# Output stores at the end of the layer: finer prompt tiles on the sync queue, sample rows issued from the GpSimd queue

A Trainium2 kernel in raw Bass, reviewed for correctness before it was run.

## The reference

~~~python
import jax, jax.numpy as jnp
from jax import lax
import numpy as np
D_MODEL = 2048
BATCH = 1
SEQ = 256
DEPTH = 1
DEC_BATCH = 8
DEC_SEQ = 4
PAST_LEN = 256
PAGE_SIZE = 128
N_HEADS = 16
HEAD_DIM = 64
D_ATTN = N_HEADS * HEAD_DIM
D_CONV = 1024
CONV_W = 3
D_FF = ((8 * D_MODEL // 3 + 255) // 256) * 256
Q_BLOCK = 128
RMS_EPS = 1e-6
ATTN_SCALE = HEAD_DIM ** -0.5
FORGET_BIAS_INIT = 4.0
IN_SIZES = (D_ATTN, D_ATTN, D_ATTN, N_HEADS, D_CONV, D_CONV, D_CONV, D_MODEL, D_MODEL)
N_IN = sum(IN_SIZES)
kernel_name = "fox_shortconv_gated_hybrid_step"
def _rmsnorm(x, g):
    xf = x.astype(jnp.float32)
    y = xf * lax.rsqrt(jnp.mean(xf * xf, axis=-1, keepdims=True) + RMS_EPS)
    return (y * g.astype(jnp.float32)).astype(x.dtype)
def _split_cols(z, sizes):
    offs = np.cumsum(sizes)[:-1].tolist()
    return jnp.split(z, offs, axis=-1)
def _adaln(c, w_ada, b_ada):
    m = jax.nn.silu(c) @ w_ada + b_ada
    return jnp.split(m[:, None, :], 6, axis=-1)
def _mixer_inputs(x, shift, scale, g_pre, w_in, b_f):
    B, T, _ = x.shape
    h = _rmsnorm(x, g_pre) * (1.0 + scale) + shift
    q, k, v, f, u, bg, cg, ga, gb = _split_cols(h @ w_in, IN_SIZES)
    logf = jax.nn.log_sigmoid((f + b_f).astype(jnp.float32))
    heads = lambda t: t.reshape(B, T, N_HEADS, HEAD_DIM)
    return heads(q), heads(k), heads(v), logf, cg * u, bg, ga, gb
def _fox_softmax(s, cum_q, cum_k, mask):
    bias = jnp.swapaxes(cum_q, 1, 2)[..., :, None] - jnp.swapaxes(cum_k, 1, 2)[..., None, :]
    logits = s.astype(jnp.float32) * ATTN_SCALE + bias.astype(jnp.float32)
    logits = jnp.where(mask, logits, -jnp.inf)
    return jax.nn.softmax(logits, axis=-1)
def _prompt_attention(q, k, v, cum):
    B, T, H, Dh = q.shape
    nb = T // Q_BLOCK
    qb = q.reshape(B, nb, Q_BLOCK, H, Dh).swapaxes(0, 1)
    cb = cum.reshape(B, nb, Q_BLOCK, H).swapaxes(0, 1)
    kpos = jnp.arange(T, dtype=jnp.int32)
    pb = kpos.reshape(nb, Q_BLOCK)
    def block(args):
        q_i, c_i, p_i = args
        s = jnp.einsum('bqhd,bkhd->bhqk', q_i, k)
        p = _fox_softmax(s, c_i, cum, kpos[None, :] <= p_i[:, None])
        return jnp.einsum('bhqk,bkhd->bqhd', p.astype(v.dtype), v)
    o = lax.map(block, (qb, cb, pb))
    return o.swapaxes(0, 1).reshape(B, T, H, Dh)
def _sample_attention(q, k_new, v_new, cum_q, cum_all, k_past, v_past):
    P = k_past.shape[1]
    T = q.shape[1]
    s = jnp.concatenate([jnp.einsum('bqhd,bkhd->bhqk', q, k_past),
                         jnp.einsum('bqhd,bkhd->bhqk', q, k_new)], axis=-1)
    qpos = P + jnp.arange(T, dtype=jnp.int32)
    kpos = jnp.arange(P + T, dtype=jnp.int32)
    p = _fox_softmax(s, cum_q, cum_all, kpos[None, :] <= qpos[:, None]).astype(v_new.dtype)
    return (jnp.einsum('bhqk,bkhd->bqhd', p[..., :P], v_past)
            + jnp.einsum('bhqk,bkhd->bqhd', p[..., P:], v_new))
def _conv_causal(zp, w_conv, T):
    y = zp[:, 0:T] * w_conv[0]
    for j in range(1, CONV_W):
        y = y + zp[:, j:j + T] * w_conv[j]
    return y
def _finish(x, o, y_conv, bg, ga, gb, gate1, shift2, scale2, gate2,
            w_oa, w_ob, w_o, g_post1, g_pre2, w_ffn_in, w_ffn_out, g_post2):
    B, T, _ = x.shape
    a = o.reshape(B, T, D_ATTN) @ w_oa
    b = (bg * y_conv) @ w_ob
    m = (jax.nn.sigmoid(ga) * a + jax.nn.sigmoid(gb) * b) @ w_o
    x = x + gate1 * _rmsnorm(m, g_post1)
    h = _rmsnorm(x, g_pre2) * (1.0 + scale2) + shift2
    g, u = jnp.split(h @ w_ffn_in, 2, axis=-1)
    f = (jax.nn.silu(g) * u) @ w_ffn_out
    return x + gate2 * _rmsnorm(f, g_post2)
def setup_inputs(seed: int = 0) -> dict:
    key = jax.random.key(seed)
    ks = jax.random.split(key, 24)
    n_pages = PAST_LEN // PAGE_SIZE
    n_pool = (DEC_BATCH * n_pages * 5) // 4
    nrm = lambda k, shape, s=1.0: jax.random.normal(k, shape, jnp.float32) * s
    page_table = jax.random.permutation(ks[0], n_pool)[:DEC_BATCH * n_pages]
    page_table = page_table.reshape(DEC_BATCH, n_pages).astype(jnp.int32)
    return {
        "x_prompt": nrm(ks[1], (BATCH, SEQ, D_MODEL)),
        "x_sample": nrm(ks[2], (DEC_BATCH, DEC_SEQ, D_MODEL)),
        "cache_k": nrm(ks[3], (DEPTH, n_pool, PAGE_SIZE, N_HEADS, HEAD_DIM)),
        "cache_v": nrm(ks[4], (DEPTH, n_pool, PAGE_SIZE, N_HEADS, HEAD_DIM)),
        "cache_logf": jax.nn.log_sigmoid(FORGET_BIAS_INIT + nrm(ks[5], (DEPTH, n_pool, PAGE_SIZE, N_HEADS), 0.5)),
        "state_conv": nrm(ks[6], (DEPTH, DEC_BATCH, CONV_W - 1, D_CONV)),
        "page_table": page_table,
        "c_prompt": nrm(ks[7], (BATCH, D_MODEL)),
        "c_sample": nrm(ks[8], (DEC_BATCH, D_MODEL)),
        "w_ada": nrm(ks[9], (DEPTH, D_MODEL, 6 * D_MODEL), 0.5 * D_MODEL ** -0.5),
        "b_ada": nrm(ks[10], (DEPTH, 6 * D_MODEL), 0.02),
        "g_pre1": 1.0 + nrm(ks[11], (DEPTH, D_MODEL), 0.02),
        "w_in": nrm(ks[12], (DEPTH, D_MODEL, N_IN), D_MODEL ** -0.5),
        "b_f": FORGET_BIAS_INIT + nrm(ks[13], (DEPTH, N_HEADS), 0.5),
        "w_conv": nrm(ks[14], (DEPTH, CONV_W, D_CONV), CONV_W ** -0.5),
        "w_oa": nrm(ks[15], (DEPTH, D_ATTN, D_MODEL), D_ATTN ** -0.5),
        "w_ob": nrm(ks[16], (DEPTH, D_CONV, D_MODEL), D_CONV ** -0.5),
        "w_o": nrm(ks[17], (DEPTH, D_MODEL, D_MODEL), D_MODEL ** -0.5),
        "g_post1": 1.0 + nrm(ks[18], (DEPTH, D_MODEL), 0.02),
        "g_pre2": 1.0 + nrm(ks[19], (DEPTH, D_MODEL), 0.02),
        "w_ffn_in": nrm(ks[20], (DEPTH, D_MODEL, 2 * D_FF), D_MODEL ** -0.5),
        "w_ffn_out": nrm(ks[21], (DEPTH, D_FF, D_MODEL), D_FF ** -0.5),
        "g_post2": 1.0 + nrm(ks[22], (DEPTH, D_MODEL), 0.02),
    }
def reference(x_prompt, x_sample, cache_k, cache_v, cache_logf, state_conv, page_table,
              c_prompt, c_sample, w_ada, b_ada, g_pre1, w_in, b_f, w_conv, w_oa, w_ob, w_o,
              g_post1, g_pre2, w_ffn_in, w_ffn_out, g_post2):
    n_pages = page_table.shape[1]
    xp, xs = x_prompt, x_sample
    kp_l, vp_l, fp_l, cp_l, ks_l, vs_l, fs_l, cs_l = [], [], [], [], [], [], [], []
    for l in range(DEPTH):
        shared = (w_oa[l], w_ob[l], w_o[l], g_post1[l], g_pre2[l], w_ffn_in[l], w_ffn_out[l], g_post2[l])
        sh1, sc1, gt1, sh2, sc2, gt2 = _adaln(c_prompt, w_ada[l], b_ada[l])
        q, k, v, logf, zc, bg, ga, gb = _mixer_inputs(xp, sh1, sc1, g_pre1[l], w_in[l], b_f[l])
        cum = jnp.cumsum(logf, axis=1)
        o = _prompt_attention(q, k, v, cum)
        T = xp.shape[1]
        y_conv = _conv_causal(jnp.pad(zc, ((0, 0), (CONV_W - 1, 0), (0, 0))), w_conv[l], T)
        xp = _finish(xp, o, y_conv, bg, ga, gb, gt1, sh2, sc2, gt2, *shared)
        kp_l.append(k); vp_l.append(v); fp_l.append(logf); cp_l.append(zc[:, T - (CONV_W - 1):])
        sh1, sc1, gt1, sh2, sc2, gt2 = _adaln(c_sample, w_ada[l], b_ada[l])
        q, k, v, logf, zc, bg, ga, gb = _mixer_inputs(xs, sh1, sc1, g_pre1[l], w_in[l], b_f[l])
        Bd, Ts = xs.shape[:2]
        k_past = cache_k[l][page_table].reshape(Bd, n_pages * PAGE_SIZE, N_HEADS, HEAD_DIM)
        v_past = cache_v[l][page_table].reshape(Bd, n_pages * PAGE_SIZE, N_HEADS, HEAD_DIM)
        f_past = cache_logf[l][page_table].reshape(Bd, n_pages * PAGE_SIZE, N_HEADS)
        P = n_pages * PAGE_SIZE
        cum_all = jnp.cumsum(jnp.concatenate([f_past.astype(jnp.float32), logf], axis=1), axis=1)
        o = _sample_attention(q, k, v, cum_all[:, P:], cum_all, k_past, v_past)
        zp = jnp.concatenate([state_conv[l].astype(zc.dtype), zc], axis=1)
        y_conv = _conv_causal(zp, w_conv[l], Ts)
        xs = _finish(xs, o, y_conv, bg, ga, gb, gt1, sh2, sc2, gt2, *shared)
        ks_l.append(k); vs_l.append(v); fs_l.append(logf); cs_l.append(zp[:, Ts:])
    return (xp, xs,
            jnp.stack(kp_l), jnp.stack(vp_l), jnp.stack(fp_l), jnp.stack(cp_l),
            jnp.stack(ks_l), jnp.stack(vs_l), jnp.stack(fs_l), jnp.stack(cs_l))
_drawn_inputs = setup_inputs
def setup_inputs(seed=0):
    import zlib
    import numpy as np
    out = dict(_drawn_inputs(seed))
    spreads = {}
    factors = {'cache_logf': 8.0, 'g_post1': 8.0, 'g_pre2': 23.221, 'g_post2': 33.091}
    for name, (base, spread) in spreads.items():
        noise = np.random.default_rng([zlib.crc32(name.encode()), seed]).standard_normal(out[name].shape)
        drawn = base * np.exp(spread * noise) if base else spread * noise
        out[name] = __import__('jax').numpy.asarray(drawn.astype(out[name].dtype))
    for name, factor in factors.items():
        out[name] = (out[name] * factor).astype(out[name].dtype)
    return out
~~~

## The kernel before

This version passed the check below.

Parts that the change does not touch are left out, as marked.

~~~python
from contextlib import ExitStack, contextmanager
import numpy as np
import concourse.bass as bass
import concourse.mybir as mybir
from concourse.alu_op_type import AluOpType as ALU
F32 = mybir.dt.float32
F32R = mybir.dt.float32r
I32 = mybir.dt.int32
ACT = mybir.ActivationFunctionType
AX = mybir.AxisListType
P = 128
EPS = 1e-6
MASKED = -1e30
RAW = 4
SPLIT = 2
SK = 4
SN = 512
MT = SN // P
class Own:
    def __init__(self, eng, sem):
        self.eng, self.sem, self.n, self.turn = eng, sem, 0, 0
    def mark(self, ins):
# ... lines 23 to 38 left out
def layer(nc, x_prompt, x_sample, cache_k, cache_v, cache_logf, state_conv, page_table, c_prompt,
          c_sample, w_ada, b_ada, g_pre1, w_in, b_f, w_conv, w_oa, w_ob, w_o, g_post1, g_pre2,
          w_ffn_in, w_ffn_out, g_post2, y_prompt, y_sample, k_prompt, v_prompt, logf_prompt,
          conv_prompt, k_sample, v_sample, logf_sample, conv_sample):
    _, TP, D = x_prompt.shape
    SB, ST, _ = x_sample.shape
    TS = SB * ST
    NT = TP + TS
    _, POOL, PAGE, H, DH = cache_k.shape
    NPG = page_table.shape[1]
    DA = H * DH
    DC = w_conv.shape[2]
    CW = w_conv.shape[1]
    DFF = w_ffn_out.shape[1]
    KT = D // P
    KA = DA // P
    KC = DC // P
    KF = DFF // P
    NC = 1 + SB
    NMOD = 6
    SCALE = DH ** -0.5
    PAST = NPG * PAGE
    assert PAGE == P and NPG == 2 and DH == 64 and TP == 2 * P and CW == 3 and KT == 16
    assert KA == 8 and KC == 8 and NT <= 512 and KF == 11 * SK and SB == 8 and ST == 4
    CQ, CK, CV = 0, DA, 2 * DA
    CF = 3 * DA
    CU = CF + H
    CB, CC = CU + DC, CU + 2 * DC
    CGA = CU + 3 * DC
    CGB = CGA + D
    HALVES = DC // SN
    PER_HALF = 3 * KT // SK
    HALF = SK // 2
    X_DVE = 10
    EARLY = 4
    N_UCB = 0
    N_QKV = N_UCB + EARLY + HALVES * PER_HALF
    N_MIX = N_QKV + HALVES * PER_HALF
    MIXES = D // SN
    PER_MIX = 2 * (KT // SK) + 2 * (KA // SK)
    N_O = N_MIX + MIXES * PER_MIX
    PER_O = KT // SK
# ... lines 81 to 85 left out
    CUT = 6
    ROUNDS = EARLY + CUT * (KT // SK)
    assert N_UCB + ROUNDS == N_QKV
    G_UCB = 0
    G_QKV = G_UCB + ROUNDS
    G_MIX = G_QKV + 3 * HALVES
    G_O = G_MIX + 4 * MIXES
    G_F1 = G_O + MIXES
    G_F2 = G_F1 + 2 * F1S
    G_END = G_F2 + MIXES
    BT = KT - MT
    R_PAGES = N_MIX // RAW
    PAGE_TURNS = SB // 2
    R_MIX = R_PAGES + NPG * PAGE_TURNS
    R_O = R_MIX + MIXES * PER_MIX // RAW
    R_F1 = R_O + MIXES * PER_O // RAW
    R_F2 = R_F1 + F1S * PER_F1 // RAW
    SPARE = 2
    ADA_G = NMOD * D // SN + SPARE
    ADA_FIRST = 2 * D // SN + SPARE
    ADA_AT = (0, 2, 5, 7, 10, 12, 15, 17)
    QKV = HALVES * PER_HALF
    A_B1 = ADA_FIRST
    A_QKV = A_B1 + 1
    ADA_MAIN = A_QKV + len(ADA_AT)
    O_ADA = 3
    ADA_T = ADA_MAIN + O_ADA
    ADA_F = ADA_T + 2
    F_ADA = ADA_G - ADA_F
    assert ADA_FIRST == 2 * SK + SPARE and F_ADA == 2 and (ADA_T - SPARE) * SN == 5 * D
    PIECE = 2
    PIECES = KT // PIECE
    Q_O = 0
    Q_F = Q_O + KT
    M_O = 0
    M_F = M_O + 1
    LAST = KT - 1
    H_HI = KT // PIECE
    ROWS = ([("k", half, b) for half in range(2) for b in range(3)]
            + [("v", 0, 0), ("v", 0, 1), ("v", 1, 0), ("v", 1, 1), ("v", 0, 2), ("v", 1, 2)])
    ROW_BANK = (4, 5, 4, 5, 6, 7, 6, 7, 2, 3, 7, 2)
    KEYS = PAST + TS
    CT = KA // 2
    ctx = ExitStack()
    with ctx:
        def sem(name):
            return ctx.enter_context(nc.semaphore(name))
# ... lines 133 to 151 left out
        cT = place("cT", [P, KT, 32])
        f_s = place("f_s", [P, KT, TS], where=o_c)
        o_sel = at[0]
        sel = place("sel", [H, KA, 2 * ST])
        sel4 = place("sel4", [ST, 4, ST])
        c4 = place("c4", [ST, ST])
        selq = place("selq", [32 + ST, CT, 32])
        cq = place("cq", [H, TS])
        lf = place("lf", [H, NT])
        lfr = place("lfr", [P, 3, H])
# ... lines 162 to 166 left out
        ada_sb = place("ada_sb", [P, SN])
        x_s = place("x_s", [P, KT, TS], where=o_ada)
        o_rstd = at[0]
        rstd = place("rstd", [P, NT])
        sums_s = place("sums_s", [P, SK, TS], where=o_rstd)
        lfc = place("lfc", [P, SB, NPG, H], where=at[0] - -(-4 * NT // 32) * 32)
        raw = [place(f"raw{s}", [P, SK, SN]) for s in range(RAW)]
# ... lines 174 to 180 left out
        R = at[0]
# ... lines 182 to 233 left out
        pick = place("pick", [DH + H, H], F32R, where=w); w += H * 4
        newk = place("newk", [32 + ST, TS], where=w); w += TS * 4
        assert w <= o_qkv, (w, o_qkv)
        w = off_split
# ... lines 238 to 241 left out
        v_rows.append(place("v_rows1", [P, 2, 512], where=w)); w += 2 * 512 * 4
        v_new = place("v_new", [TS, DA], where=w); w += DA * 4
        pT_s = place("pT_s", [P, 3 * P], where=w); w += 3 * P * 4
        pT_p = [place(f"pT_p{j}", [P, 3 * P], where=w + j * 3 * P * 4) for j in range(2)]; w += 6 * P * 4
# ... lines 246 to 277 left out
        sg = place("sg", [P, MT, NT], where=tail)
        y_rows = place("y_rows", [P, 3, D], where=R)
        bank = [ctx.enter_context(nc.psum_tensor(f"bank{b}", [P, 512], F32)) for b in range(8)]
        s_c, s_rows, s_bf, s_x, s_wf, s_table, s_lfc = (sem(n) for n in (
# ... lines 282 to 318 left out
        mix_half = sem("mix_half")
        y_ps, y_out, f_gated, s_yout = sem("y_ps"), sem("y_out"), sem("f_gated"), sem("yout_done")
        x1_ps, x1_rows = sem("x1_ps"), sem("x1_rows")
        xs_done, sums_done = sem("xs_done"), sem("sums_done")
        Y_TILES = 1 + 2 * MIXES
        Y_BANKS = ((4, 5), (0, 1), (2, 3), (6, 7))
# ... lines 325 to 329 left out
        def early_cols(v):
            return slice(v % 2 * (SN // 2), (v % 2 + 1) * (SN // 2))
        def x_copied(kt):
            return (bank_turn, kt + 1) if kt < X_DVE else (x_act, kt - X_DVE + 1)
# ... lines 334 to 340 left out
        def row_tile(n):
            name, half, b = ROWS[n]
            at_ = slice(512 * half, 512 * half + 512)
            if name == "k":
                return k_rows[0:min(P, NT - b * P), b, at_]
            return v_rows[half][:, b, :] if b < 2 else v_new[:, at_]
        def copy_row(eng, copy, n):
            dst = row_tile(n)
            eng.wait_ge(rowT_ps, n + 1)
            copy(dst, bank[ROW_BANK[n]][0:dst.shape[0], :]).then_inc((rowT_a, rowT_d)[n % 2], 1)
        def y_tile(n):
            if n == 0:
                return y_rows[:, 2, 0:SN]
            c, b = (n - 1) // 2, (n - 1) % 2
            return y_rows[:, b, SN * c:SN * c + SN]
        def sample_out(e):
            rows = slice(DH * e, DH * e + DH)
            src = bank[6][rows, :].rearrange("p (r c x) -> p c r x", r=2, x=32)
            return rows, src[:, 0:CT, :, ST * e:ST * e + ST]
# ... lines 360 to 363 left out
        def _(sp):
# ... lines 365 to 382 left out
            def load_rounds(n0, n1):
                for n in range(n0, n1):
                    c, k0, kn = round_of(n)
                    cols = slice(round_cols[c], round_cols[c] + SN)
                    if kn == SK:
                        load_w(N_UCB + n, n % RAW, wv_in[k0 // SK, :, :, cols])
                    else:
                        sp.wait_ge(raw_turn, N_UCB + n + 1)
                        sp.dma_start(raw[n % RAW][:, 0:kn, :],
                                     wv_early[k0 // kn, :, :, cols]).then_inc(raw_full[n % RAW], 16)
            for b in range(2):
                sp.dma_start(x_rows[:, b, :], x_prompt[0, b * P:b * P + P, :]).then_inc(s_x, 16)
            sp.dma_start(x_rows[0:TS, 2, :], x_sample.rearrange("s t n -> (s t) n")).then_inc(s_x, 16)
            load_first(0)
            load_rounds(0, 1)
# ... lines 398 to 421 left out
                    ga = A_QKV + ADA_AT.index(u - 1)
                    for q in range(SK):
                        load_ada(SK * ga + q, q, wv_ada[q, :, :, (ga - SPARE) * SN:(ga - SPARE + 1) * SN])
            sp.wait_ge(s_table, 16)
            def load_mix(i, t):
                if t in (0, 2):
                    sp.wait_ge(sK_ps, 4 * (SB - 1 + t // 2))
                if t in (1, 3):
                    sp.wait_ge(page_used, SB - 1 + t // 2)
                if t < 4:
                    src = wv_in[t, :, :, bass.ds(CGA + i * SN, SN)]
                elif t < 6:
                    src = wv_oa[t - 4, :, :, bass.ds(i * SN, SN)]
                elif t < 10:
                    src = wv_in[t - 6, :, :, bass.ds(CGB + i * SN, SN)]
                else:
                    src = wv_ob[t - 10, :, :, bass.ds(i * SN, SN)]
                if t == 0 and isinstance(i, int):
                    sp.wait_ge(raw_turn, N_MIX + 1)
                    sp.dma_start(raw[0][:, 0:HALF, :], src[:, 0:HALF, :]).then_inc(mix_half, 16)
                    sp.dma_start(raw[0][:, HALF:SK, :], src[:, HALF:SK, :]).then_inc(raw_full[0], 16)
                elif t in (4, 10):
                    sp.wait_ge(raw_turn, N_MIX + PER_MIX * i + t + 1)
                    sp.sem_inc(own_sp, 1)
                    sp.dma_start(raw[t % RAW][:, :, :], src).then_inc(raw_full[t % RAW], 16)
                else:
                    load_w(N_MIX + PER_MIX * i + t, t % RAW, src)
            def load_pages(s, kv):
                slot = 2 * (s % 2) + kv
                pages = [sp.value_load(table[0:1, s * NPG + pg:s * NPG + pg + 1], min_val=0, max_val=POOL - 1)
                         for pg in range(NPG)]
                if s < 2:
                    sp.wait_ge(raw_turn, N_MIX + slot + 1)
                elif kv == 0:
                    sp.wait_ge(sK_ps, 4 * (s - 1))
                else:
                    sp.wait_ge(page_used, s - 1)
                for pg, r in enumerate(pages):
                    sp.dma_start(raw[slot][:, 2 * pg:2 * pg + 2, :].rearrange("p a n -> p (a n)"),
                                 (cache_k, cache_v)[kv][0, bass.ds(r, 1), :, :, :].rearrange("a p h d -> p (a h d)")
                                 ).then_inc(raw_full[slot], 16)
            for s in range(2):
                load_pages(s, 0)
                load_pages(s, 1)
            load_pages(2, 0)
            for s in range(2, SB - 1):
                load_pages(s + 1, 0)
                load_pages(s, 1)
            load_mix(0, 0)
            load_pages(SB - 1, 1)
            for t in range(1, PER_MIX):
                load_mix(0, t)
            with sp.Fori(1, MIXES) as i:
                for t in range(PER_MIX):
                    load_mix(i, t)
            def load_o(i):
                for t in range(PER_O):
                    load_w(N_O + PER_O * i + t, t, wv_o[t, :, :, bass.ds(i * SN, SN)])
            def load_group(ga, ring):
                for q in range(SK):
                    load_ada(SK * ga + q, q, wv_ada[q, :, :, bass.ds((ga - SPARE) * SN, SN)], ring)
            with sp.Fori(0, O_ADA) as i:
                load_o(i)
                sp.wait_ge(mm_turn, MT * (SPLIT + N_O))
                sp.wait_ge(m_done, MIXES + 1)
                load_group(ADA_MAIN + i, ada_o)
            load_o(O_ADA)
            load_group(ADA_T, ada_o)
            def load_t(q):
                sp.dma_start(ada_t[q][:, :, :],
                             wv_ada[q, :, :, (ADA_T + 1 - SPARE) * SN:(ADA_T + 2 - SPARE) * SN]).then_inc(ada_t_full[q], 16)
            sp.wait_ge(act_hi, H_HI + 2 + 4)
            sp.wait_ge(act_lo, 6 + 4)
            for q in range(2):
                load_t(q)
            def load_f1(i, ga=None, first=False):
                for t in range(PER_F1):
                    part, k = (t % 2, t // 2) if first else (t // 4, t % 4)
                    col = part * DFF + i * SN
                    load_w(N_F1 + PER_F1 * i + t, t % RAW, wv_f1[k, :, :, bass.ds(col, SN)])
                    if first and t == 3:
                        sp.wait_ge(mm_turn, MT * (SPLIT + N_F1))
                        for q in range(2, SK):
                            load_t(q)
                    if ga is not None and t == (7 if first else 2):
                        load_group(ga, ada_o)
            load_f1(0, ADA_F, True)
            sp.wait_ge(mm_turn, MT * (SPLIT + N_F1))
            load_f1(1)
            load_f1(2, ADA_F + 1)
            with sp.Fori(1 + F_ADA, F1S) as i:
                load_f1(i)
            for t in range(2 * PER_F2):
                g = t // (KF // SK)
                load_w(N_F2 + t, t % RAW, wv_f2[t % (KF // SK), :, :, g * SN:g * SN + SN])
            sp.wait_ge(y_out, 1)
            for a in range(SK):
                sp.dma_start(y_sample.rearrange("s t (c a n) -> a (s t) c n", a=SK, n=P)[a],
                             y_tile(0)[TS * a:TS * a + TS, :].rearrange("t (c n) -> t c n", n=P)).then_inc(s_yout, 16)
            for c in range(4):
                sp.wait_ge(y_out, 2 * c + 3)
                cols = slice(SN * c, SN * c + SN)
                sp.dma_start(y_prompt[0].rearrange("(b p) n -> p b n", p=P)[:, :, cols], y_rows[:, 0:2, cols]).then_inc(s_yout, 16)
            sp.wait_ge(s_yout, 16 * (SK + 4))
        @block.tensor
        def _(pe):
            def product(n, first, last, G, kt0, hi, lo, buf, between=None, inside=None, tiles=SK, banks=0):
                pe.wait_ge(raw_turn, RAW + n + 1)
                for mt in range(MT):
                    if mt == 2 and between is not None:
                        ada_transpose(between)
                    if inside is not None:
                        inside(mt)
                    if first and G is not None:
                        pe.wait_ge(bank_turn, BT + MT * G + mt + 1)
                    cols = slice(mt * P, mt * P + P)
                    for a in range(tiles):
                        acc, kt = bank[banks + mt][:, 0:NT], kt0 + a
                        pe.matmul(acc, w_hi[buf][:, a, cols], lo[:, kt, :], start=first and a == 0, stop=False)
                        pe.matmul(acc, w_hi[buf][:, a, cols], hi[:, kt, :], start=False, stop=False)
                        mm = pe.matmul(acc, w_lo[buf][:, a, cols], hi[:, kt, :], start=False,
                                       stop=last and a == tiles - 1)
                    mm.then_inc(mm_turn, 1)
            def ada_slot(q, use, ring=ada, full=ada_full, cols=slice(0, SN)):
                pe.wait_ge(full[q], 16 * use)
                for a in range(SK):
                    mm = pe.matmul(bank[4][32 * a:32 * a + 32, 0:cols.stop - cols.start], cT[:, SK * q + a, :],
                                   ring[q % len(ring)][:, a, cols],
                                   start=q == 0, stop=q == SK - 1, tile_position=(0, 32 * a))
                mm.then_inc(ada_turn, 1)
            def ada_transpose(g, tiles=MT):
                pe.wait_ge(ada_copied, g + 2)
                pe.wait_ge(ada_mods, g + 1)
                for m in range(tiles):
                    mm = pe.transpose(bank[5][:, m * P:m * P + P], ada_sb[:, m * P:m * P + P], ident[:, :])
                mm.then_inc(ada_T, 1)
            pe.sem_inc(mm_turn, MT * SPLIT)
            pe.sem_inc(ada_turn, RAW)
            pe.sem_inc(ada_T, 1)
            def keep_warm(times, out=bank[6]):
                for _ in range(times):
                    pe.matmul(out[:, 0:TP], ones[:, 0:P], ones[:, 0:TP], start=True, stop=True)
            pe.wait_ge(consts, 1)
            keep_warm(7)
            pe.wait_ge(s_c, 32)
            for kt in range(KT):
                mm = pe.transpose(bank[6][:, NC * kt:NC * (kt + 1)], c_rows[:, kt * P:kt * P + P], ident[0:NC, 0:NC])
            mm.then_inc(cT_ps, 1)
            def turn_rows_in():
                pe.wait_ge(s_rows, 16 * 7)
                nv, nb = 4 * KT + CW * KC, NMOD * KT
                pe.transpose(bank[5][:, 0:nv], vec_rows[:, :], ident[0:nv, 0:nv])
                pe.transpose(bank[5][:, P:P + nb], b_rows[:, :], ident[0:nb, 0:nb])
                for kt in range(KC):
                    mm = pe.transpose(bank[5][:, 2 * P + 2 * SB * kt:2 * P + 2 * SB * (kt + 1)],
                                      st_rows[:, kt * P:kt * P + P], ident[0:2 * SB, 0:2 * SB])
                mm.then_inc(rows_ps, 1)
            def turn_x(kt):
                pe.wait_ge(s_x, 48)
                if kt >= 4:
                    pe.wait_ge(*x_copied(kt - 4))
                for b in range(3):
                    rows = min(P, NT - b * P)
                    mm = pe.transpose(bank[kt % 4][:, b * P:b * P + rows], x_rows[0:rows, b, kt * P:kt * P + P],
                                      ident[0:rows, 0:rows])
                mm.then_inc(x_ps, 1)
            def ada_group(g, ring=ada, late=0):
                pe.wait_ge(ada_copied, g + 1)
                for q in range(SK):
                    ada_slot(q, g + 1 - SPARE - late, ring)
            def round_product(n, between=None, inside=None):
                c, k0, kn = round_of(n)
                if n < EARLY:
                    pe.wait_ge(early_lo, 1)
                else:
                    pe.wait_ge(act_lo, k0 // SK + 1)
                product(N_UCB + n, True, True, G_UCB + n, k0, a_hi, a_lo, n % SPLIT, between, inside, kn)
            def early_slot(q, v):
                ada_slot(q, v // 2 + 1, full=(ada_full, ada_right)[v % 2], cols=early_cols(v))
            pe.wait_ge(cT_ready, 1)
            pe.wait_ge(ada_copied, 1)
            keep_warm(4)
            for kt in range(X_DVE):
                turn_x(kt)
            turn_rows_in()
            for q in range(SK):
                early_slot(q, 0)
            pe.wait_ge(diag_done, 1)
            for b in range(3):
                rows = min(P, NT - b * P)
                mm = pe.matmul(bank[7][:, b * P:b * P + rows], ones[0:rows, 0:P], diag[0:rows, b, 0:rows],
                               start=True, stop=True)
            mm.then_inc(diag_ps, 1)
            pe.wait_ge(vec_ready, 1)
            ada_transpose(0, HALF)
            for kt in range(X_DVE, X_DVE + 4):
                turn_x(kt)
            pe.wait_ge(ada_copied, 2)
            for q in range(SK):
# ... lines 621 to 783 left out
            def scores(s):
# ... lines 785 to 792 left out
                for j in range(2):
                    rows = slice(DH * j, DH * j + DH)
                    pe.matmul(bank[j][:, 0:P], qT[rows, s, 0:P], kT[rows, s, 0:P], start=False, stop=True,
                              tile_position=(DH * j, 0), skip_group_check=True)
                for j in range(2):
                    rows = slice(DH * j, DH * j + DH)
                    pe.matmul(bank[j][:, P:3 * P], qT[rows, s, P:TP], kT[rows, s, 0:TP], start=False, stop=True,
                              tile_position=(DH * j, 0), skip_group_check=True).then_inc(S_ps, 1)
# ... lines 801 to 834 left out
            def turn_s(s):
# ... lines 836 to 840 left out
                for pg in range(2):
                    pe.transpose(bank[4][:, pg * P:pg * P + P], s_s[:, pg * P:pg * P + P], ident[:, :])
                pe.transpose(bank[4][0:TS, PAST:PAST + P], s_s[:, PAST:KEYS], ident[:, :]).then_inc(sP_ps, 1)
            def sample_values(s):
                if s < 0:
# ... lines 846 to 851 left out
                for blk in range(3):
                    for c in range(CT):
                        acc, cols = bank[5][32 * c:32 * c + 32, 0:TP], slice(blk * P + 32 * c, blk * P + 32 * c + 32)
                        if blk < 2:
                            lhs, rhs = pT_s[:, cols], pages[:, 2 * blk + c // 2, c % 2 * TP:c % 2 * TP + TP]
                        else:
                            lhs, rhs = pT_s[0:TS, cols], v_new[:, TP * c:TP * c + TP]
                        mm = pe.matmul(acc, lhs, rhs, start=blk == 0, stop=blk == 2, tile_position=(0, 32 * c),
                                       skip_group_check=True)
# ... lines 861 to 974 left out
            def first_f1():
# ... lines 976 to 981 left out
                for h in range(2):
# ... lines 983 to 986 left out
                    for mt in range(MT):
                        if h == 0:
                            pe.wait_ge(bank_turn, BT + MT * G_F1 + mt + 1)
                        elif mt == 1:
                            ada_transpose(ADA_T + 1)
                        acc, cols = bank[mt][:, 0:NT], slice(mt * P, mt * P + P)
                        for a in (PIECE * h, PIECE * h + 1):
                            pe.matmul(acc, w_hi[0][:, a, cols], a_lo[:, a, :], start=a == 0, stop=False)
                            pe.matmul(acc, w_hi[0][:, a, cols], a_hi[:, a, :], start=False, stop=False)
                            mm = pe.matmul(acc, w_lo[0][:, a, cols], a_hi[:, a, :], start=False, stop=False)
                        if h == 1:
                            mm.then_inc(mm_turn, 1)
# ... lines 999 to 1029 left out
            pe.wait_ge(xs_done, 1)
            for n in range(Y_TILES):
                if n == 1:
                    pe.wait_ge(bank_turn, BT + MT * (G_END + 1))
# ... lines 1034 to 1038 left out
                if n == 0:
                    pe.wait_ge(sqr_done, MT + 2 * LAST)
                    pe.wait_ge(sq_done, Q_F + KT)
                    for b in range(2):
                        at_ = slice(b * P, b * P + P)
                        pe.matmul(bank[7][:, b:b + 1], sqr[:, at_], ones[:, 0:1], start=True, stop=False)
                        pe.matmul(bank[7][:, b:b + 1], sq4[:, MT - 1, at_], ones[:, 0:1], start=False, stop=True)
# ... lines 1046 to 1048 left out
                if n >= 4:
                    pe.wait_ge(y_out, n - 3)
                turn_out(n, f_T, f_s, 1).then_inc(y_ps, 1)
        @block.scalar
        def _(act):
# ... lines 1054 to 1075 left out
            nc.scalar.preload_act_table_set("natural_log_exp_and_others")
            def copy_ada(g, cols=SN):
                act.wait_ge(ada_turn, RAW + SK * g + SK)
                act.wait_ge(ada_T, g + 1)
                nc.scalar.copy(ada_sb[:, 0:cols], bank[4][:, 0:cols]).then_inc(ada_copied, 1)
            def split_act(src, kt, dst, kd, tiles=SK):
                nc.scalar.copy(dst[:, kd:kd + tiles, :], src[:, bass.ds(kt, tiles), :]).then_inc(act_hi, 1)
# ... lines 1083 to 1250 left out
            def copy_pT_s(s):
# ... lines 1252 to 1256 left out
                nc.scalar.copy(pT_s[:, 0:PAST], bank[4][:, 0:PAST])
                nc.scalar.copy(pT_s[0:TS, PAST:PAST + P], bank[4][0:TS, PAST:PAST + P]).then_inc(sP_out, 1)
            def copy_o_s(s):
                if s < 0:
# ... lines 1261 to 1452 left out
            def copy_x1(n):
                act.wait_ge(x1_ps, n + 1)
                nc.scalar.copy(y_tile(n), bank[Y_BANKS[n % 4][0]][:, :]).then_inc(x1_rows, 1)
            copy_x1(0)
            act.wait_ge(ms_done, 5)
            own.mark(nc.scalar.activation(roots[:, 0:3], small[:, 12:15], ACT.Ln))
            own.wait()
            nc.scalar.activation(roots[:, 0:3], roots[:, 0:3], ACT.Exp, scale=-0.5).then_inc(root_done, 1)
            for n in range(1, Y_TILES):
                copy_x1(n)
        @block.vector
        def _(dve):
# ... lines 1465 to 1546 left out
            def prepare_scale(visit, c, a0=0, a1=SK):
# ... lines 1548 to 1554 left out
                v = xn[c % 2][:, a0:a1, TP:NT]
                own.mark(tt(v, xT[:, k0:k1, TP:NT], rstd[:, TP:NT].unsqueeze(1).broadcast_to([P, a1 - a0, TS]),
                            ALU.mult))
                own.wait()
# ... lines 1559 to 1737 left out
            def copy_sums():
# ... lines 1739 to 1757 left out
                for s in range(SB):
                    at_ = slice(PAST + ST * s, PAST + ST * s + ST)
                    own.mark(nc.vector.tensor_copy(bias_s[:, s, at_], bank[7][:, at_]))
                own.wait()
# ... lines 1762 to 1929 left out
            def cross_sum(c, left, right, total):
                k = slice(SK * c, SK * c + SK)
                own.mark(tt(sq4[:, :, :], left[:, k, :], right[:, k, :], ALU.mult))
                own.wait()
# ... lines 1934 to 2126 left out
            dve.wait_ge(sqr_done, MT + 2 * LAST)
            sums = [v[:, TP:NT].unsqueeze(1).broadcast_to([P, SK, TS]) for v in (sqr, sq4[:, MT - 1, :])]
            tt(sums_s[:, :, :], sums[0], sums[1], ALU.add).then_inc(sums_done, 1)
            gate_f(MIXES - 1).then_inc(f_gated, 1)
# ... lines 2131 to 2135 left out
            own.wait()
            own.mark(tt(roots[:, 3:6], roots[:, 3:6], roots[:, 0:3], ALU.mult))
            own.wait()
            own.mark(ts(roots[:, 3:6], roots[:, 3:6], -0.5, 1.5, ALU.mult, ALU.add))
            own.wait()
            own.mark(tt(roots[:, 6:9], roots[:, 3:6], roots[:, 0:3], ALU.mult))
            own.wait()
            for n in range(Y_TILES):
                y, b = y_tile(n), (n - 1) % 2 if n else 2
                dve.wait_ge(x1_rows, n + 1)
                dve.wait_ge(y_ps, n + 1)
                stt(y, bank[Y_BANKS[n % 4][1]][:, :], roots[:, 6 + b:7 + b], y, ALU.mult, ALU.add).then_inc(y_out, 1)
        @block.gpsimd
        def _(pool):
            own = Own(pool, own_pool)
            g = nc.gpsimd
            own.mark(g.memset(ident[:, :], 0.0))
            own.mark(g.memset(ones[:, :], 1.0))
            own.mark(g.memset(mask_q[:, :], 0.0))
            own.mark(g.memset(sel[:, :, :], 0.0))
            own.mark(g.memset(selq[:, :, :], 0.0))
            own.mark(g.memset(sel4[:, :, :], 0.0))
            own.mark(g.memset(c4[:, :], 0.0))
            own.wait()
            g.affine_select(out=ident[:, :], in_=ident[:, :], compare_op=ALU.not_equal, fill=1.0, base=0,
                            pattern=[[-1, P]], channel_multiplier=1).then_inc(consts, 1)
            g.affine_select(out=mask_q[:, P:TP], in_=mask_q[:, P:TP], compare_op=ALU.is_ge, fill=MASKED, base=0,
                            pattern=[[-1, P]], channel_multiplier=1).then_inc(consts, 1)
            for par in range(2):
                part = sel[:, :, ST * par:ST * par + ST]
                own.mark(g.affine_select(out=part, in_=part, compare_op=ALU.not_equal, fill=1.0, base=-par,
                                         pattern=[[-2, KA], [0, ST]], channel_multiplier=1))
            own.mark(g.affine_select(out=sel4[:, :, :], in_=sel4[:, :, :], compare_op=ALU.not_equal, fill=1.0, base=0,
                                     pattern=[[0, 4], [-1, ST]], channel_multiplier=1))
            own.mark(g.affine_select(out=c4[:, :], in_=c4[:, :], compare_op=ALU.is_ge, fill=MASKED, base=0,
                                     pattern=[[-1, ST]], channel_multiplier=1))
            own.wait()
            own.mark(g.tensor_copy(selq[0:H, :, 0:4 * ST], sel[:, :, :].rearrange("h (c r) x -> h c (r x)", r=2)))
            g.tensor_copy(selq[32:32 + ST, :, 0:4 * ST], sel4[:, :, :].rearrange("u a t -> u (a t)").unsqueeze(1)
                          .broadcast_to([ST, CT, 4 * ST])).then_inc(pool_sel, 1)
            pool.wait_ge(x_upd, 4)
            pool.wait_ge(s_table, 16)
            pages = lfc[:, :, :, :].rearrange("p s g h -> p (s g) h")
            with pool.Fori(0, SB * NPG) as n:
                r = pool.value_load(table[0:1, bass.ds(n, 1)], min_val=0, max_val=POOL - 1)
                pool.dma_start(pages[:, bass.ds(n, 1), :].rearrange("p a h -> p (a h)"),
                               cache_logf[0, bass.ds(r, 1), :, :].rearrange("a p h -> p (a h)")).then_inc(s_lfc, 16)
            pool.wait_ge(z_out, 1)
            pool.dma_start(conv_prompt[0, 0, :, :], z_rows[0:2, :]).then_inc(s_zout, 16)
            pool.dma_start(conv_sample[0].rearrange("s t n -> (s t) n"), z_rows[2:2 + 2 * SB, :]).then_inc(s_zout, 16)
            pool.wait_ge(lfr_done, 1)
            for b in range(2):
                pool.dma_start(logf_prompt[0, 0, b * P:b * P + P, :], lfr[:, b, :]).then_inc(s_out, 16)
            pool.dma_start(logf_sample[0].rearrange("s t h -> (s t) h"), lfr[0:TS, 2, :]).then_inc(s_out, 16)
            pool.wait_ge(pool_sel, 1)
            pool.wait_ge(ada_turn, RAW + SK * ADA_MAIN)
            own.mark(g.memset(bias_s[:, :, PAST:KEYS], MASKED))
            own.mark(g.memset(newk[:, :], 0.0))
            pool.wait_ge(s_zout, 32)
            for j in range(2):
                own.mark(g.memset(suf[j][:, :, :, 1, :], 0.0))
            own.wait()
            g.tensor_copy(newk[32:32 + ST, :].rearrange("u (s t) -> u s t", s=SB),
                          c4[:, :].unsqueeze(1).broadcast_to([ST, SB, ST])).then_inc(fixed, 1)
            pool.wait_ge(fixed, 1)
            own.mark(g.memset(upto[:, :], 1.0))
            own.mark(g.memset(after[:, :], 1.0))
            own.wait()
            own.mark(g.affine_select(out=upto[:, 0:P], in_=upto[:, 0:P], compare_op=ALU.is_ge, fill=0.0, base=0,
                                     pattern=[[1, P]], channel_multiplier=-1))
            g.affine_select(out=after[:, :], in_=after[:, :], compare_op=ALU.is_gt, fill=0.0, base=0,
                            pattern=[[-1, P]], channel_multiplier=1).then_inc(sums_ready, 1)
            own.mark(g.memset(q_bd[:, :, :], 0.0))
            own.wait()
            def samples_q(s):
                if s > 0:
                    pool.wait_ge(sS_ps, s)
                for e in range(2):
                    rows = slice(DH * e, DH * e + DH)
                    dst = q_bd[rows, :, :].rearrange("p c (r x) -> p c r x", r=2)[:, :, :, ST * e:ST * e + ST]
                    ins = g.tensor_copy(dst, sample_cols(qT, rows, s))
                ins.then_inc(sQ, 1)
            pool.wait_ge(bank_turn, BT + MT * (G_QKV + 5))
            samples_q(0)
            pool.wait_ge(rowT_a, 3)
            pool.wait_ge(rowT_d, 3)
            pool.dma_start(k_prompt[0, 0].rearrange("(b p) h d -> p b (h d)", p=P), k_rows[:, 0:2, :]).then_inc(s_kout, 16)
            pool.dma_start(k_sample[0].rearrange("s t h d -> (s t) (h d)"), k_rows[0:TS, 2, :]).then_inc(s_kout, 16)
            samples_q(1)
            pool.wait_ge(rowT_a, 6)
            pool.wait_ge(rowT_d, 6)
            for half in range(2):
                pool.dma_start(v_prompt[0, 0].rearrange("(b p) h d -> p b (h d)", p=P)[:, :, 512 * half:512 * half + 512],
                               v_rows[half][:, :, :]).then_inc(s_out, 16)
            pool.dma_start(v_sample[0].rearrange("s t h d -> (s t) (h d)"), v_new[:, :]).then_inc(s_out, 16)
            for s in range(2, SB):
                samples_q(s)
            pool.wait_ge(x1_done, PIECES)
            pool.wait_ge(ada_T, ADA_G + 1)
            g.tensor_copy(x_s[:, :, :], xT[:, :, TP:NT]).then_inc(xs_done, 1)
            pool.wait_ge(s_out, 16 * 6)
            pool.wait_ge(s_kout, 32)
            pool.wait_ge(s_zout, 32)
_INS = ["x_prompt", "x_sample", "cache_k", "cache_v", "cache_logf", "state_conv", "page_table", "c_prompt",
        "c_sample", "w_ada", "b_ada", "g_pre1", "w_in", "b_f", "w_conv", "w_oa", "w_ob", "w_o", "g_post1",
        "g_pre2", "w_ffn_in", "w_ffn_out", "g_post2"]
def kernel(**inputs):
    from concourse import bacc
    from concourse.bass_utils import run_bass_kernel_spmd
    nc = bacc.Bacc("TRN2", target_bir_lowering=False, num_devices=1)
    arrays, args = {}, []
    for name in _INS:
        a = np.ascontiguousarray(inputs[name])
        arrays[f"in_{name}"] = a
        args.append(nc.dram_tensor(f"in_{name}", a.shape, mybir.dt.from_np(a.dtype), kind="ExternalInput").ap())
    B, T, D = arrays["in_x_prompt"].shape
    SB, ST, _ = arrays["in_x_sample"].shape
    L, _, _, H, DH = arrays["in_cache_k"].shape
    _, _, CP, DC = arrays["in_state_conv"].shape
    outs = [(B, T, D), (SB, ST, D), (L, B, T, H, DH), (L, B, T, H, DH), (L, B, T, H), (L, B, CP, DC),
            (L, SB, ST, H, DH), (L, SB, ST, H, DH), (L, SB, ST, H), (L, SB, CP, DC)]
    for i, shape in enumerate(outs):
        args.append(nc.dram_tensor(f"out_{i}", shape, F32, kind="ExternalOutput").ap())
    layer(nc, *args)
    r = run_bass_kernel_spmd(nc, [arrays], core_ids=[0])
    return tuple(r.results[0][f"out_{i}"] for i in range(len(outs)))
~~~

## The change

The final stores are spread over two issuing engines, so that the sync engine no longer spends issue time on the four sample stores. GpSimd takes the `y_sample` stores, while the sync engine stores `y_prompt` one [128, 512] tile at a time, each as soon as its `y_out` count is reached, instead of waiting for both row blocks of a column group. The shared semaphore `s_yout` still counts every store, and the sync engine waits for the full total before the kernel ends.

~~~diff
--- before.py
+++ after.py
@@ -513,17 +513,13 @@
                 load_f1(i)
             for t in range(2 * PER_F2):
                 g = t // (KF // SK)
                 load_w(N_F2 + t, t % RAW, wv_f2[t % (KF // SK), :, :, g * SN:g * SN + SN])
-            sp.wait_ge(y_out, 1)
-            for a in range(SK):
-                sp.dma_start(y_sample.rearrange("s t (c a n) -> a (s t) c n", a=SK, n=P)[a],
-                             y_tile(0)[TS * a:TS * a + TS, :].rearrange("t (c n) -> t c n", n=P)).then_inc(s_yout, 16)
-            for c in range(4):
-                sp.wait_ge(y_out, 2 * c + 3)
-                cols = slice(SN * c, SN * c + SN)
-                sp.dma_start(y_prompt[0].rearrange("(b p) n -> p b n", p=P)[:, :, cols], y_rows[:, 0:2, cols]).then_inc(s_yout, 16)
-            sp.wait_ge(s_yout, 16 * (SK + 4))
+            for n in range(1, Y_TILES):
+                c, b = (n - 1) // 2, (n - 1) % 2
+                sp.wait_ge(y_out, n + 1)
+                sp.dma_start(y_prompt[0, b * P:b * P + P, SN * c:SN * c + SN], y_tile(n)).then_inc(s_yout, 16)
+            sp.wait_ge(s_yout, 16 * (SK + Y_TILES - 1))
         @block.tensor
         def _(pe):
             def product(n, first, last, G, kt0, hi, lo, buf, between=None, inside=None, tiles=SK, banks=0):
                 pe.wait_ge(raw_turn, RAW + n + 1)
@@ -2227,8 +2223,12 @@
             for half in range(2):
                 pool.dma_start(v_prompt[0, 0].rearrange("(b p) h d -> p b (h d)", p=P)[:, :, 512 * half:512 * half + 512],
                                v_rows[half][:, :, :]).then_inc(s_out, 16)
             pool.dma_start(v_sample[0].rearrange("s t h d -> (s t) (h d)"), v_new[:, :]).then_inc(s_out, 16)
+            pool.wait_ge(y_out, 1)
+            for a in range(SK):
+                pool.dma_start(y_sample.rearrange("s t (c a n) -> a (s t) c n", a=SK, n=P)[a],
+                               y_tile(0)[TS * a:TS * a + TS, :].rearrange("t (c n) -> t c n", n=P)).then_inc(s_yout, 16)
             for s in range(2, SB):
                 samples_q(s)
             pool.wait_ge(x1_done, PIECES)
             pool.wait_ge(ada_T, ADA_G + 1)
~~~

## The check

The check is the build for the chip, then a run in the instruction-level simulator with its race detector on. The run must end, and the outputs must be finite and agree with the reference within bounds. The ways it can end:

A. it passes
B. a data race: two accesses to the same memory (SBUF, PSUM or DRAM) that nothing orders, a PSUM bank conflict among them
C. a semaphore race: a wait that different increments can meet, or an increment or clear that is not ordered with a wait and can change what the wait sees
D. deadlock or hang: instructions wait on each other for ever, whether the build finds the cycle, the simulator stops, or the run times out
E. NaN or inf turns up in an output or on the way
F. wrong values: finite, but they differ from the reference by more than the check allows
G. a read of memory that was never written or still holds another tile's data, or an access out of bounds
H. the build refuses the kernel: no space, an operand or instruction that the hardware rules do not allow, or a check of the builder such as low-precision accumulation
I. the chip stops the program with an error

## The review, before the run

**Order within GpSimd's program (highest risk).** The new block opens with `pool.wait_ge(y_out, 1)`. It stands after the `v_sample` store and before `for s in range(2, SB): samples_q(s)`. GpSimd runs its stream in order, so nothing below that wait happens until `y_out` reaches 1.

The first increment of `y_out` comes from VectorE's last loop at n = 0: `stt(y, bank[...]...).then_inc(y_out, 1)`. In the code shown this is the only writer of `y_out`. It stands behind `dve.wait_ge(y_ps, n + 1)`.

`y_ps` is raised by TensorE in `turn_out(n, f_T, f_s, 1).then_inc(y_ps, 1)`. TensorE enters that loop only after `pe.wait_ge(xs_done, 1)`.

`xs_done` is raised by `g.tensor_copy(x_s[:, :, :], xT[:, :, TP:NT]).then_inc(xs_done, 1)`. That instruction is in GpSimd's stream, below the new wait. The cycle is therefore GpSimd on `y_out`, VectorE on `y_ps`, TensorE on `xs_done`, and back to GpSimd. No initial value breaks it: the lines shown give no starting increment to `y_out` or `xs_done`, and both waits ask for 1.

**An earlier stop on the same path.** `samples_q(2)` to `samples_q(7)` also lie below the wait. Each rewrites `q_bd` and raises `sQ`. Only `samples_q(0)` and `samples_q(1)` run before it, so `sQ` stays at 2 of 8.

TensorE's sample scores for s = 2 need the third count; that wait is in left-out lines, but `sQ` has no other visible purpose. The sync engine's `sp.wait_ge(sK_ps, 4 * (s - 1))` page loads would then stop too. The final tile depends on all eight samples' attention, so the run probably stalls there, long before the `xs_done` wait. The visible `xs_done` cycle suffices even without this.

**Counts of `s_yout`.** `Y_TILES = 1 + 2 * 4 = 9`. GpSimd issues SK = 4 stores and the sync engine 8, so the total is 12 * 16 = 192. The wait is `16 * (SK + Y_TILES - 1)` = 192. Two queues share the semaphore, but only the full total is waited for, so no partial count can be mistaken. The count adds up.

**Prompt stores.** For n = 1..8, `c, b = (n - 1) // 2, (n - 1) % 2` matches `y_tile`. `sp.wait_ge(y_out, n + 1)` is the count after VectorE finishes tile n, since it writes tiles in order 0..8. Source and destination are both [128, 512] F32. The 8 stores cover 2 row blocks by 4 column groups exactly once. This is safe.

**Sample stores.** The access patterns are unchanged: 32 rows per `a` (TS = 32), four column groups of 128. There is no transpose, so issuing from GpSimd is allowed. `y_tile(0)` is `y_rows[:, 2, 0:SN]`, apart from the prompt tiles in blocks 0 and 1, and `y_out` ≥ 1 orders the store after its writer.

**End of the program.** GpSimd does not wait on `s_yout`, but the sync engine waits for all 12 stores. This is sufficient.

**Races, numerics, uninitialised reads.** The arithmetic and buffer placement are unchanged. The only new accesses are DMA reads of finished tiles, each behind a `y_out` wait.

**Build.** A wait placed too early is legal to emit. Slices and dtypes agree, so no refusal is expected. The stall should show when the simulator finds every engine waiting.

The place deserving the least trust is `pool.wait_ge(y_out, 1)` above the `samples_q` loop and the `xs_done` copy. After `xs_done`, the same block would not have closed this cycle.

Chances: A 1%, B 1%, C 1%, D 95%, E 0%, F 0%, G 1%, H 1%, I 0%.

Forecast: D

## The result

The version deadlocked.

~~~text
DeadlockException: Deadlock detected!
simulate(): machine quiescent with 7 timeline(s) still parked — deadlock:
  core 0 I-11706: parked on DeviceAcquire { device: Engine { engine: Activation, component: WAIT_STAGE }, role: OTHER, parts: DeviceParts { mask: 65535, mode: 0 } }
  core 0 I-11706: parked on SemWait { wait: SyncWait { sync_type: semaphore, id: 207, ant_name: Some("sS_max"), wait_mode: sem_ge_imm, wait_value: Some(3), wait_reg: None }, receive_overhead_ns: 8 }
  core 0 I-11708: parked on DeviceAcquire { device: Engine { engine: Activation, component: WAIT_STAGE }, role: OTHER, parts: DeviceParts { mask: 65535, mode: 0 } }
  core 0 I-13850: parked on SemWait { wait: SyncWait { sync_type: semaphore, id: 206, ant_name: Some("sS_ps"), wait_mode: sem_ge_imm, wait_value: Some(3), wait_reg: None }, receive_overhead_ns: 11 }
  core 0 I-15248: parked on SemWait { wait: SyncWait { sync_type: semaphore, id: 219, ant_name: Some("y_out"), wait_mode: sem_ge_imm, wait_value: Some(1), wait_reg: None }, receive_overhead_ns: 8 }
  core 0 I-15326: parked on SemWait { wait: SyncWait { sync_type: semaphore, id: 216, ant_name: Some("page_used"), wait_mode: sem_ge_imm, wait_value: Some(2), wait_reg: None }, receive_overhead_ns: 0 }
  core 0 I-4844: parked on SemWait { wait: SyncWait { sync_type: semaphore, id: 205, ant_name: Some("sQ"), wait_mode: sem_ge_imm, wait_value: Some(3), wait_reg: None }, receive_overhead_ns: 12 }
  Core 0: DVE waits for PE, PE waits for PL, PL waits for DVE.
  The program has branches, so an instruction said to be still to come may never run.
  Core 0: DVE is stuck at I-13850 (EventSemaphore, just before kernel.py:1841): sS_ps (Sem206) is 2 and must be >= 3. PE I-4852 (Matmult, kernel.py:828) would add 1, but comes 8 instructions after I-4844, where PE is stuck; 5 more instructions would add to it.
  Core 0: PE is stuck at I-4844 (EventSemaphore, just before kernel.py:828): sQ (Sem205) is 2 and must be >= 3. PL I-15254 (TensorCopy, kernel.py:2212) would add 1, but comes 5 instructions after I-15248, where PL is stuck; 5 more instructions would add to it.
  Core 0: PL is stuck at I-15248 (DMACopy, kernel.py:2229): y_out (Sem219) is 0 and must be >= 1. DVE I-15119 (TensorScalarPtr, kernel.py:2143) would add 1, but comes 704 instructions after I-13850, where DVE is stuck; 8 more instructions would add to it.
[cut]
~~~

## The repair

A later version passed the same check. Against the failing version:

~~~diff
--- before.py
+++ after.py
@@ -312,18 +312,19 @@
             "rowT_ps", "rowT_a", "rowT_d", "suf_ps", "suf_done", "sufT_ps", "sufT_done"))
         S_ps, S_max, S_exp, S_norm, PT_ps, PT_out, O_ps, O_hi, O_lo = (
             sem(n) for n in ("S_ps", "S_max", "S_exp", "S_norm", "PT_ps", "PT_out", "O_ps", "O_hi", "O_lo"))
         sK_ps, sK_a, sK_d, sK_new, sQ, sS_ps, sS_max, sS_exp, sS_norm, sP_ps, sP_out, sO_sb, sOT, sO_hi, sO_lo = (
             sem(n) for n in ("sK_ps", "sK_a", "sK_d", "sK_new", "sQ", "sS_ps", "sS_max", "sS_exp", "sS_norm",
                              "sP_ps", "sP_out", "sO_sb", "sOT", "sO_hi", "sO_lo"))
         page_used = sem("page_used")
         mix_half = sem("mix_half")
         y_ps, y_out, f_gated, s_yout = sem("y_ps"), sem("y_out"), sem("f_gated"), sem("yout_done")
+        s_ysout = sem("ysout_done")
         x1_ps, x1_rows = sem("x1_ps"), sem("x1_rows")
         xs_done, sums_done = sem("xs_done"), sem("sums_done")
         Y_TILES = 1 + 2 * MIXES
         Y_BANKS = ((4, 5), (0, 1), (2, 3), (6, 7))
         own_act, own_dve, own_pool, own_sp = sem("own_act"), sem("own_dve"), sem("own_pool"), sem("own_sp")
         def slots(w):
             return w[0].rearrange("(q a p) n -> q p a n", a=SK, p=P)
         wv_ada, wv_in, wv_oa, wv_ob, wv_o, wv_f1, wv_f2 = map(
             slots, (w_ada, w_in, w_oa, w_ob, w_o, w_ffn_in, w_ffn_out))
@@ -512,19 +513,19 @@
             with sp.Fori(1 + F_ADA, F1S) as i:
                 load_f1(i)
             for t in range(2 * PER_F2):
                 g = t // (KF // SK)
                 load_w(N_F2 + t, t % RAW, wv_f2[t % (KF // SK), :, :, g * SN:g * SN + SN])
             for n in range(1, Y_TILES):
                 c, b = (n - 1) // 2, (n - 1) % 2
                 sp.wait_ge(y_out, n + 1)
                 sp.dma_start(y_prompt[0, b * P:b * P + P, SN * c:SN * c + SN], y_tile(n)).then_inc(s_yout, 16)
-            sp.wait_ge(s_yout, 16 * (SK + Y_TILES - 1))
+            sp.wait_ge(s_yout, 16 * (Y_TILES - 1))
         @block.tensor
         def _(pe):
             def product(n, first, last, G, kt0, hi, lo, buf, between=None, inside=None, tiles=SK, banks=0):
                 pe.wait_ge(raw_turn, RAW + n + 1)
                 for mt in range(MT):
                     if mt == 2 and between is not None:
                         ada_transpose(between)
                     if inside is not None:
                         inside(mt)
@@ -2218,27 +2219,28 @@
             pool.dma_start(k_prompt[0, 0].rearrange("(b p) h d -> p b (h d)", p=P), k_rows[:, 0:2, :]).then_inc(s_kout, 16)
             pool.dma_start(k_sample[0].rearrange("s t h d -> (s t) (h d)"), k_rows[0:TS, 2, :]).then_inc(s_kout, 16)
             samples_q(1)
             pool.wait_ge(rowT_a, 6)
             pool.wait_ge(rowT_d, 6)
             for half in range(2):
                 pool.dma_start(v_prompt[0, 0].rearrange("(b p) h d -> p b (h d)", p=P)[:, :, 512 * half:512 * half + 512],
                                v_rows[half][:, :, :]).then_inc(s_out, 16)
             pool.dma_start(v_sample[0].rearrange("s t h d -> (s t) (h d)"), v_new[:, :]).then_inc(s_out, 16)
-            pool.wait_ge(y_out, 1)
-            for a in range(SK):
-                pool.dma_start(y_sample.rearrange("s t (c a n) -> a (s t) c n", a=SK, n=P)[a],
-                               y_tile(0)[TS * a:TS * a + TS, :].rearrange("t (c n) -> t c n", n=P)).then_inc(s_yout, 16)
             for s in range(2, SB):
                 samples_q(s)
             pool.wait_ge(x1_done, PIECES)
             pool.wait_ge(ada_T, ADA_G + 1)
             g.tensor_copy(x_s[:, :, :], xT[:, :, TP:NT]).then_inc(xs_done, 1)
+            pool.wait_ge(y_out, 1)
+            for a in range(SK):
+                pool.dma_start(y_sample.rearrange("s t (c a n) -> a (s t) c n", a=SK, n=P)[a],
+                               y_tile(0)[TS * a:TS * a + TS, :].rearrange("t (c n) -> t c n", n=P)).then_inc(s_ysout, 16)
+            pool.wait_ge(s_ysout, 16 * SK)
             pool.wait_ge(s_out, 16 * 6)
             pool.wait_ge(s_kout, 32)
             pool.wait_ge(s_zout, 32)
 _INS = ["x_prompt", "x_sample", "cache_k", "cache_v", "cache_logf", "state_conv", "page_table", "c_prompt",
         "c_sample", "w_ada", "b_ada", "g_pre1", "w_in", "b_f", "w_conv", "w_oa", "w_ob", "w_o", "g_post1",
         "g_pre2", "w_ffn_in", "w_ffn_out", "g_post2"]
 def kernel(**inputs):
     from concourse import bacc
     from concourse.bass_utils import run_bass_kernel_spmd
~~~

## Which parts matter

Each of these was run through the same check:

- only the part of the repair at lines 321 to 321 (from `x1_ps, x1_rows = sem("x1_ps"), sem("x1_rows")`) of the failing version: deadlocked, as before
- only the part of the repair at lines 521 to 521 (from `sp.wait_ge(s_yout, 16 * (SK + Y_TILES - 1))`) of the failing version: deadlocked, as before
- only the part of the repair at lines 2227 to 2230 (from `pool.wait_ge(y_out, 1)`) of the failing version: deadlocked, as before
- the repair without its part at lines 521 to 521 (from `sp.wait_ge(s_yout, 16 * (SK + Y_TILES - 1))`) of the failing version: deadlocked, as before
- the repair without its part at lines 2227 to 2230 (from `pool.wait_ge(y_out, 1)`) of the failing version: deadlocked, as before
- the repair without its part at lines 2236 to 2236 (from `pool.wait_ge(s_out, 16 * 6)`) of the failing version: produced NaN or inf ("output 0 (1, 256, 2048): relative error 2.304e-06 (under 2e-2 is asked for); farthest at (0, 172, 383): -27.45358657836914 for -27.453336715698242 / output 1 (8, 4, 2048): relative error nan (under 2e-2 is asked for); farthest at (0, 0, 0): nan for 23.394367218017578; 65536 of 65536 elements are not finite / output 2 (1, 1, 256, 16, 64): relative error 6.216e-07 (under 2e-2 is asked for); farthest at (0, 0, 66, 3, 61): 3.39306378364563 for 3.393068313598633")

## Why

**The fault.** The change puts `pool.wait_ge(y_out, 1)` and the four `y_sample` stores into GpSimd's stream between the `v_sample` store and `for s in range(2, SB): samples_q(s)`. The wait therefore stands above six calls of `samples_q`, and above the copy that raises `xs_done`. A GpSimd instruction below the wait cannot run until `y_out` is 1.

**The order of events.** `samples_q(0)` and `samples_q(1)` stand above the wait and bring `sQ` to 2. GpSimd then stops. The tool places it at "I-15248 (DMACopy, kernel.py:2229): y_out (Sem219) is 0 and must be >= 1".

The next increment of `sQ` is I-15254, 5 instructions below, with "5 more" after it. That is 1 + 5 = 6, the six trips s = 2 to 7, so I-15254 belongs to s = 2.

In TensorE's stream the wait for `sQ` >= 3 (I-4844) stands 8 instructions above I-4852, which would raise `sS_ps` to 3. In VectorE's stream the wait for `sS_ps` >= 3 (I-13850) stands 704 instructions above I-15119, the first `stt(...).then_inc(y_out, 1)`. One plus "8 more" gives the 9 trips of `Y_TILES`.

So GpSimd waits for VectorE, VectorE for TensorE, and TensorE for GpSimd. The parked waits on `sS_max` and `page_used` stand outside the cycle that the tool names; the lines that raise those two semaphores are left out.

A second cycle lies behind the first. TensorE stands at `pe.wait_ge(xs_done, 1)` above the transposes that raise `y_ps`, VectorE needs `y_ps` for its first `y_out`, and the `xs_done` copy is also below GpSimd's wait. By the code, a place between the `samples_q` loop and that copy would hang as well (not run).

**What the repair does.** It removes lines 2227 to 2230 and puts the block below the `xs_done` copy, before line 2236. Nothing below the wait there feeds VectorE's first `y_out`, so the cycle is gone. This is a cure: the check passes.

It also counts the sample stores on a new semaphore, `s_ysout`. The sync engine's last wait then has to drop to `16 * (Y_TILES - 1)` = 128.

**What the partial runs show.**
- The declaration alone, or the new total at line 521 alone, leaves the early wait in place and deadlocks.
- The repair without the removal at 2227 also deadlocks, with the early wait still there.
- The removal alone deadlocks. No sample store is left, so `s_yout` gets 8 * 16 = 128 against a wait for 192. This is another hang by arithmetic; its message is not printed.
- The repair without line 521 deadlocks. The sample stores now count on `s_ysout`, so again 128 stands against 192.
- The repair without the block at 2236 ends, but output 1 has 65536 of 65536 elements not finite, since nothing stores `y_sample`. Output 0 is within bounds in that run.

The removal, the re-insertion and, given the new semaphore, the new total are thus each needed. The finer `y_prompt` stores stay in the passing version and have no part in the fault.

**Not settled.** A smaller repair by count would be to move the four lines below the `xs_done` copy and keep `s_yout`, whose total is 12 * 16 = 192 as waited for (not run). Whether the checker would accept `s_yout` fed from two issuing engines is not shown. Nor is it shown whether `pool.wait_ge(s_ysout, 16 * SK)` is needed.

## On a chip

It would hang on a chip too. The Trainium skill's PSUM page gives GpSimd's queue as strict FIFO, and its page on debugging hangs lists an unsatisfiable set of semaphore waits as a cause, ending in `NRT_TIMEOUT` or status 1204. This rests on those pages and the code; no chip run is shown.

## The review in hindsight

The forecast was right. The deciding step was to read what lies below the new wait in the same stream: "GpSimd runs its stream in order, so nothing below that wait happens until `y_out` reaches 1." From there the review closed a full cycle through `xs_done`. It also said the run would probably stop sooner, with `sQ` "at 2 of 8", which is the value in the message.

One detail is loose. For the sync engine's stop the review names the page loads behind `sp.wait_ge(sK_ps, 4 * (s - 1))`. The parked wait is on `page_used` >= 2, and among the sync engine's waits only `load_pages(3, 1)` asks for 2. `load_pages(4, 0)`, issued before it, needs `sK_ps` >= 12, so that wait had already passed. Stepping through the loop `for s in range(2, SB - 1)` would have shown that the key and value loads alternate and wait on different semaphores. The forecast did not depend on it.

The count of `s_yout` at 192 was correct for the changed code. The run of the removal alone, which leaves that wait short, agrees with it.

## What to carry to other kernels

When a store and its wait move from one engine's stream to another, list everything below the new place in that stream and follow each semaphore it raises until it is clear that none leads to the awaited value. A wait on a kernel's last results belongs below the last instruction of that engine which those results need. When increments move or change semaphore, add up every final wait again: here 128 against 192 deadlocked by itself, by arithmetic. Dropping stores in place of moving them left an output unwritten.
